# A change to a kernel

A Trainium2 kernel in Tile. Each change is traced through the code before it is run; then its result is given, and at the end why.

## The inputs

From the reference program:

~~~python
D_MODEL = 2048
BATCH = 1
SEQ = 256
DEPTH = 1
DIFF_WIDTH = D_MODEL // 2
SB_WIDTH = D_MODEL - DIFF_WIDTH
DIFF_QK_DIM = 64
DIFF_V_DIM = 2 * DIFF_QK_DIM
DIFF_HEADS = DIFF_WIDTH // DIFF_V_DIM
SB_HEAD_DIM = 128
SB_HEADS = SB_WIDTH // SB_HEAD_DIM
D_FF = 4 * D_MODEL
ROPE_THETA = 500000.0
ROPE_FRACTION_DEN = 4
BLOCK_Q = 128
NORM_EPS = 1e-6
NEG_INF = -1e30
PROJ_SPLITS = (
    2 * DIFF_HEADS * DIFF_QK_DIM,
    2 * DIFF_HEADS * DIFF_QK_DIM,
    DIFF_HEADS * DIFF_V_DIM,
    SB_HEADS * SB_HEAD_DIM,
    SB_HEADS * SB_HEAD_DIM,
    SB_HEADS * SB_HEAD_DIM,
)
PROJ_WIDTH = sum(PROJ_SPLITS)
kernel_name = "hymba_diff_stickbreaking_hybrid"
_first_inputs = setup_inputs
_narrow_inputs = setup_inputs
_drawn_inputs = setup_inputs
def setup_inputs(seed: int = 0) -> dict:
    key = jax.random.key(seed)
    ks = jax.random.split(key, 16)
    f32 = jnp.float32
    def normal(k, shape, scale):
        return jax.random.normal(k, shape, f32) * scale
    return {
        "x": normal(ks[0], (BATCH, SEQ, D_MODEL), 1.0),
        "ln1": 1.0 + normal(ks[1], (DEPTH, D_MODEL), 0.02),
        "w_in": normal(ks[2], (DEPTH, D_MODEL, PROJ_WIDTH), D_MODEL ** -0.5),
        "lambda_q1": normal(ks[3], (DEPTH, DIFF_QK_DIM), 0.1),
        "lambda_k1": normal(ks[4], (DEPTH, DIFF_QK_DIM), 0.1),
        "lambda_q2": normal(ks[5], (DEPTH, DIFF_QK_DIM), 0.1),
        "lambda_k2": normal(ks[6], (DEPTH, DIFF_QK_DIM), 0.1),
        "diff_head_norm": 1.0 + normal(ks[7], (DEPTH, DIFF_V_DIM), 0.02),
        "sb_head_norm": 1.0 + normal(ks[8], (DEPTH, SB_HEAD_DIM), 0.02),
        "w_out": normal(ks[9], (DEPTH, DIFF_WIDTH + SB_WIDTH, D_MODEL), (DIFF_WIDTH + SB_WIDTH) ** -0.5),
        "ln2": 1.0 + normal(ks[10], (DEPTH, D_MODEL), 0.02),
        "w_mlp_in": normal(ks[11], (DEPTH, D_MODEL, D_FF), D_MODEL ** -0.5),
        "w_mlp_out": normal(ks[12], (DEPTH, D_FF, D_MODEL), 0.2 * D_FF ** -0.5),
        "ln_f": 1.0 + normal(ks[13], (D_MODEL,), 0.02),
    }
def setup_inputs(seed=0):
    import zlib
    import numpy as np
    out = dict(_first_inputs(seed))
    spreads = {}
    factors = {'ln1': 2.785,
     'lambda_q1': 4.798,
     'lambda_k1': 3.482,
     'lambda_q2': 8.0,
     'diff_head_norm': 6.236,
     'sb_head_norm': 5.155,
     'ln2': 8.0,
     'ln_f': 2.775}
    for name, (base, spread) in spreads.items():
        noise = np.random.default_rng([zlib.crc32(name.encode()), seed]).standard_normal(out[name].shape)
        drawn = base * np.exp(spread * noise) if base else spread * noise
        out[name] = jnp.asarray(drawn.astype(out[name].dtype))
    for name, factor in factors.items():
        out[name] = (out[name] * factor).astype(out[name].dtype)
    return out
def setup_inputs(seed=0):
    out = dict(_narrow_inputs(seed))
    wider = {'lambda_q2': 12.0, 'diff_head_norm': 3.85, 'sb_head_norm': 3.8, 'ln_f': 3.12}
    for name, times in wider.items():
        mean = out[name].mean()
        out[name] = (mean + times * (out[name] - mean)).astype(out[name].dtype)
    return out
def setup_inputs(seed=0):
    import zlib
    import numpy as np
    out = dict(_drawn_inputs(seed))
    spreads = {}
    factors = {'lambda_q2': 6.33}
    for name, (base, spread) in spreads.items():
        noise = np.random.default_rng([zlib.crc32(name.encode()), seed]).standard_normal(out[name].shape)
        drawn = base * np.exp(spread * noise) if base else spread * noise
        out[name] = jnp.asarray(drawn.astype(out[name].dtype))
    for name, factor in factors.items():
        out[name] = (out[name] * factor).astype(out[name].dtype)
    return out
~~~

## The kernel

This version passes the check below.

~~~python
import math
from collections import deque
from contextlib import ExitStack
import concourse.bass as bass
import concourse.tile as tile
from concourse import mybir
from concourse.masks import make_identity
from concourse._compat import with_exitstack
F32 = mybir.dt.float32
F32R = mybir.dt.float32r
BF16 = mybir.dt.bfloat16
AF = mybir.ActivationFunctionType
ALU = mybir.AluOpType
AX = mybir.AxisListType
PSUM = bass.MemoryType.PSUM
P = 128
S = 256
D = 2048
DFF = 4 * D
NT = S // P
KT = D // P
NB = 512
CK = 4
HK = 2
HG = 4
EPS = 1e-6
TINY = 1e-36
NEG = -1e30
BIG = 2.0 ** 95
FMAX = 3.4028235e38
LN_IN = 2.0 ** -32
LN_OUT = -16.0 * math.log(2.0)
LAM_INIT = 0.8 - 0.6 * math.exp(-0.3 * 0)
W_BUFS = 3
S_BUFS = 4
START_ORDER = "x0 c0 x1 c1 m0 x2 c2 m1 c3 x3 m2 x4 c4 m3 c5 x5 m4 x6 c6 m5 c7 x7 m6"
WARM0, WARM1 = 5, 4
AHEAD = 3
@with_exitstack
def tile_hybrid_layer(
    ctx: ExitStack,
    tc: tile.TileContext,
    x: bass.AP,
    ln1: bass.AP,
    w_in: bass.AP,
    lambda_q1: bass.AP,
    lambda_k1: bass.AP,
    lambda_q2: bass.AP,
    lambda_k2: bass.AP,
    diff_head_norm: bass.AP,
    sb_head_norm: bass.AP,
    w_out: bass.AP,
    ln2: bass.AP,
    w_mlp_in: bass.AP,
    w_mlp_out: bass.AP,
    ln_f: bass.AP,
    rope: bass.AP,
    out: bass.AP,
):
    nc = tc.nc
    nc.scalar.preload_act_table_set("natural_log_exp_and_others")
    cpool = ctx.enter_context(tc.tile_pool(name="cpool", bufs=1))
    wpool = ctx.enter_context(tc.tile_pool(name="wpool", bufs=W_BUFS))
    spool = ctx.enter_context(tc.tile_pool(name="spool", bufs=S_BUFS))
    apool = ctx.enter_context(tc.tile_pool(name="apool", bufs=16))
    tiny = ctx.enter_context(tc.tile_pool(name="tiny", bufs=4))
    x_v = x[0].rearrange("(t p) c -> p t c", p=P)
    xt = [cpool.tile([P, NT, NB], F32, tag=f"x{nb}", name=f"x{nb}") for nb in range(4)]
    rows1 = cpool.tile([KT, P], F32, name="rows1")
    rows2 = cpool.tile([KT + 2, P], F32, name="rows2")
    lamv = cpool.tile([P, 4, 64], F32, name="lamv")
    rope_t = cpool.tile([P, NT, 2, 16], F32, name="rope_t")
    def small_loads():
        nc.sync.dma_start(rows2[0:KT, :], ln2[0].rearrange("(k p) -> k p", p=P))
        nc.sync.dma_start(rows2[KT:KT + 1, :], diff_head_norm)
        nc.sync.dma_start(rows2[KT + 1:KT + 2, :], sb_head_norm)
        nc.sync.dma_start(rope_t, rope)
        for i, l in enumerate((lambda_q1, lambda_k1, lambda_q2, lambda_k2)):
            nc.sync.dma_start(lamv[:, i, :], l[0].partition_broadcast(P))
    idle = cpool.tile([P, NB], BF16, name="idle")
    nc.vector.memset(idle, 0.0)
    ident = cpool.tile([P, P], F32, name="ident")
    make_identity(nc, ident)
    one_c = cpool.tile([P, 1], F32, name="one_c")
    nc.vector.memset(one_c, 1.0)
    eps_c = cpool.tile([P, 1], F32, name="eps_c")
    nc.vector.memset(eps_c, EPS * LN_IN)
    lnout_c = cpool.tile([P, 1], F32, name="lnout_c")
    nc.vector.memset(lnout_c, LN_OUT)
    three_c = cpool.tile([P, 1], F32, name="three_c")
    nc.vector.memset(three_c, 3.0)
    dmask = cpool.tile([P, 2 * P], F32, name="dmask")
    smask = cpool.tile([P, 2 * P], F32, name="smask")
    nc.gpsimd.memset(dmask, 0.0)
    nc.gpsimd.memset(smask, 0.0)
    for seg in (0, 1):
        for mask, base in ((dmask, 0), (smask, -1)):
            sl = mask[:, seg * P:(seg + 1) * P]
            nc.gpsimd.affine_select(out=sl, in_=sl, compare_op=ALU.is_ge, fill=NEG,
                                    base=base, pattern=[[-1, P]], channel_multiplier=1)
    def rsqrt_mean(ss, n, width, name, r, eps=EPS, most=FMAX):
        v = tiny.tile([P, n], F32, tag=f"v{n}", name=f"v_{name}")
        nc.vector.tensor_scalar(v, ss, 1.0 / width, eps, op0=ALU.mult, op1=ALU.add)
        nc.vector.tensor_scalar(v, v, TINY, BIG, op0=ALU.max, op1=ALU.min)
        lv = tiny.tile([P, n], F32, tag=f"lv{n}", name=f"lv_{name}")
        nc.scalar.activation(lv, v, AF.Ln, scale=LN_IN)
        r0 = tiny.tile([P, n], F32, tag=f"r0{n}", name=f"r0_{name}")
        nc.scalar.activation(r0, lv, AF.Exp, scale=-0.5, bias=lnout_c)
        a = tiny.tile([P, n], F32, tag=f"a{n}", name=f"a_{name}")
        nc.vector.scalar_tensor_tensor(a, v, -0.5, r0, op0=ALU.mult, op1=ALU.mult)
        nc.vector.tensor_tensor(a, a, r0, op=ALU.mult)
        nc.vector.scalar_tensor_tensor(a, a, 1.5, r0, op0=ALU.add, op1=ALU.mult)
        nc.vector.scalar_tensor_tensor(r, ss, most, a, op0=ALU.is_le, op1=ALU.mult)
    def split_pair(dst, ps, g, per_kt):
        if per_kt:
            for j in range(HK):
                nc.scalar.activation(dst[:, j, 0, :], ps[:, j * S:(j + 1) * S], AF.Copy, scale=g[:, j:j + 1])
            for j in range(HK):
                nc.vector.scalar_tensor_tensor(dst[:, j, 1, :], ps[:, j * S:(j + 1) * S], g[:, j:j + 1],
                                               dst[:, j, 0, :].bitcast(F32),
                                               op0=ALU.mult, op1=ALU.subtract)
        else:
            pv = ps.rearrange("p (k s) -> p k s", k=HK)
            nc.scalar.activation(dst[:, :, 0, :], pv, AF.Copy, scale=g)
            nc.vector.scalar_tensor_tensor(dst[:, :, 1, :], pv, g,
                                           dst[:, :, 0, :].bitcast(F32),
                                           op0=ALU.mult, op1=ALU.subtract)
    jobs = []
    chunks = []
    def add_chunk(view, products, after=None, pools=None):
        c = len(chunks)
        chunks.append(view)
        nh = CK // HK
        for h in range(nh):
            jobs.append((c, h, products, after if h == nh - 1 else None, pools))
    wt = {}
    sp = {}
    mlp = {"n": 0}
    state = {"dma": 0, "conv": 0, "job": 0, "ahead": AHEAD}
    def issue_dma():
        c = state["dma"]
        if c < len(chunks):
            pool = mlp["w"] if "w" in mlp and c % 2 else wpool
            t = pool.tile([P, CK, NB], F32, tag="w", name=f"w{c}")
            if c == 0:
                for h in range(2):
                    cs = slice(h * S, (h + 1) * S)
                    nc.sync.dma_start(xt[0][:, :, cs], x_v[:, :, cs])
                    if h == 0:
                        nc.sync.dma_start(rows1, ln1[0].rearrange("(k p) -> k p", p=P))
                    nc.sync.dma_start(t[:, h * HK:(h + 1) * HK, :], chunks[0][:, h * HK:(h + 1) * HK, :])
            else:
                if c < len(xt):
                    nc.sync.dma_start(xt[c], x_v[:, :, c * NB:(c + 1) * NB])
                step = HK if c == 1 else CK
                for k in range(0, CK, step):
                    ks = slice(k, k + step)
                    nc.sync.dma_start(t[:, ks, :], chunks[c][:, ks, :])
            if c == 3:
                small_loads()
            wt[c] = t
            state["dma"] += 1
    def issue_conv():
        i = state["conv"]
        if i >= len(jobs):
            return
        c, h, _, _, pools = jobs[i]
        state["conv"] += 1
        if c is None:
            return
        w = wt[c][:, h * HK:(h + 1) * HK, :]
        pool = mlp["split"] if "split" in mlp and i % 3 == 2 else spool
        ph, pl = pools or ((pool, "wh"), (pool, "wl"))
        wh = ph[0].tile([P, HK, NB], F32R, tag=ph[1], name=f"wh{i}")
        for j in (range(HK) if i == 0 else (slice(0, HK),)):
            state["wh"] = nc.scalar.copy(wh[:, j], w[:, j])
        wl = pl[0].tile([P, HK, NB], F32R, tag=pl[1], name=f"wl{i}")
        for j in (range(HK) if i == 0 else (slice(0, HK),)):
            state["wl"] = nc.vector.tensor_tensor(wl[:, j], w[:, j], wh[:, j].bitcast(F32), op=ALU.subtract)
        sp[i] = (wh, wl)
        if h == CK // HK - 1:
            del wt[c]
            issue_dma()
    side = deque()
    hooks = {}
    def tick(n=2):
        for task in list(side)[:n]:
            try:
                next(task)
            except StopIteration:
                side.remove(task)
    def run_jobs(upto, nside=3):
        while state["job"] < upto:
            i = state["job"]
            if i in hooks:
                hooks[i]()
            while state["conv"] < min(i + 1 + state["ahead"], len(jobs)):
                issue_conv()
            c, h, products, after, _ = jobs[i]
            products(h, *sp.pop(i, (None, None)))
            if after is not None:
                after()
            tick(nside)
            if n_proj <= i < n_out0:
                tick(nside)
            state["job"] += 1
    def products_acc(get_acc, act, k0, first, last):
        def f(h, wh, wl):
            acc = get_acc()
            for j in range(HK):
                kt = k0 + h * HK + j
                a = act(kt)
                for t in range(NT):
                    st = slice(t * P, (t + 1) * P)
                    s0 = first and h == 0 and j == 0
                    s1 = last and h == CK // HK - 1 and j == HK - 1
                    nc.tensor.matmul(acc[t], a[:, 0, st], wh[:, j, :], start=s0, stop=False)
                    nc.tensor.matmul(acc[t], a[:, 0, st], wl[:, j, :], start=False, stop=False)
                    state["mm"] = nc.tensor.matmul(acc[t], a[:, 1, st], wh[:, j, :], start=False, stop=s1)
        return f
    xs = [None] * (KT // HK)
    mixT = [None] * (KT // HK)
    def act_xs(kt):
        return xs[kt // HK][:, kt % HK]
    def act_mix(kt):
        while mixT[kt // HK] is None:
            tick()
        return mixT[kt // HK][:, kt % HK]
    ps_acc = ctx.enter_context(tc.tile_pool(name="ps_acc", bufs=4, space=PSUM))
    ps_tp = ctx.enter_context(tc.tile_pool(name="ps_tp", bufs=1, space=PSUM))
    attn = ExitStack()
    ap_ = attn.enter_context(tc.tile_pool(name="attn", bufs=2))
    ps_sc = attn.enter_context(tc.tile_pool(name="ps_sc", bufs=1, space=PSUM))
    ps_o = attn.enter_context(tc.tile_pool(name="ps_o", bufs=1, space=PSUM))
    def norm_columns(rows, n, name):
        gps = ps_sc.tile([P, n], F32, tag="sc", name=f"ps_{name}")
        nc.tensor.transpose(gps, rows, ident[:n, :n])
        g = cpool.tile([P, n], F32, name=name)
        nc.vector.tensor_copy(g, gps)
        return g
    gT = {}
    def keep_clock_up(n, name):
        warm = ps_acc.tile([P, NB], F32, tag="acc", name=f"warm_{name}")
        for _ in range(n):
            nc.tensor.matmul(warm, idle[:, :P], idle, start=True, stop=True)
    ghd = cpool.tile([P, 1], F32, name="ghd")
    lamc = cpool.tile([P, 2], F32, name="lamc")
    epsc = cpool.tile([P, 1], F32, name="epsc")
    mostc = cpool.tile([P, 1], F32, name="mostc")
    ss1 = cpool.tile([P, NT, 4], F32, name="ss1")
    rstd1 = cpool.tile([P, NT], F32, name="rstd1")
    rstd_dq = cpool.tile([P, NT], F32, name="rstd_dq")
    rstd_sq = cpool.tile([P, NT], F32, name="rstd_sq")
    def sumsq(dst, src, name):
        junk = cpool.tile([P, NB], F32, tag="junk", name=f"junk_{name}")
        nc.scalar.activation(junk, src, AF.Square, accum_out=dst)
    def x_pair(p2):
        if p2 == 0:
            gT[1] = norm_columns(rows1, KT, "g1T")
        pool, tag = ((ps_tp, "tp"), (ps_o, "o"))[p2 % 2]
        tp = pool.tile([P, HK * S], F32, tag=tag, name=f"xtp{p2}")
        for j in range(HK):
            kt = p2 * HK + j
            for t in range(NT):
                nc.tensor.transpose(tp[:, j * S + t * P:j * S + (t + 1) * P],
                                    xt[kt // 4][:, t, (kt % 4) * P:(kt % 4 + 1) * P], ident)
        if p2 == 0:
            keep_clock_up(WARM1, "b")
        xs[p2] = apool.tile([P, HK, 2, S], F32R, tag="act", name=f"xs{p2}")
        split_pair(xs[p2], tp, gT[1][:, p2 * HK:(p2 + 1) * HK], True)
    def x_norm():
        for nb in range(4):
            for t in range(NT):
                sumsq(ss1[:, t, nb:nb + 1], xt[nb][:, t, :], f"x{nb}{t}")
        ss1t = tiny.tile([P, NT], F32, tag="sst", name="ss1t")
        nc.vector.tensor_reduce(ss1t, ss1, axis=AX.X, op=ALU.add)
        rsqrt_mean(ss1t, NT, D, "rstd1", rstd1)
        nc.vector.tensor_scalar_mul(rstd_dq, rstd1, 64.0 ** -0.5)
        nc.vector.tensor_scalar_mul(rstd_sq, rstd1, 128.0 ** -0.5)
    def parameters():
        g = norm_columns(rows2, KT + 2, "g2T")
        gT[2] = g
        nc.vector.tensor_scalar_mul(ghd, g[:, KT:KT + 1], 1.0 - LAM_INIT)
        lamp = cpool.tile([P, 2, 64], F32, name="lamp")
        nc.vector.tensor_tensor(lamp, lamv[:, 0::2, :], lamv[:, 1::2, :], op=ALU.mult)
        lams = cpool.tile([P, 2], F32, name="lams")
        nc.vector.tensor_reduce(lams, lamp, axis=AX.X, op=ALU.add)
        lame = cpool.tile([P, 2], F32, name="lame")
        nc.scalar.activation(lame, lams, AF.Exp)
        neglam = cpool.tile([P, 1], F32, name="neglam")
        nc.vector.scalar_tensor_tensor(neglam, lame[:, 1:2], -LAM_INIT, lame[:, 0:1],
                                       op0=ALU.add, op1=ALU.subtract)
        size = cpool.tile([P, 1], F32, name="lamsize")
        nc.vector.scalar_tensor_tensor(size, neglam, -1.0, neglam, op0=ALU.mult, op1=ALU.max)
        nc.vector.tensor_scalar_max(size, size, 1.0)
        c = lamc[:, 0:1]
        nc.vector.reciprocal(c, size)
        nc.vector.tensor_tensor(lamc[:, 1:2], neglam, c, op=ALU.mult)
        nc.vector.scalar_tensor_tensor(epsc, c, EPS, c, op0=ALU.mult, op1=ALU.mult)
        nc.vector.scalar_tensor_tensor(mostc, c, FMAX, c, op0=ALU.mult, op1=ALU.mult)
    def x_norm_parameters():
        with ExitStack() as st:
            st.enter_context(tc.issue_after(state["wh"].ins))
            st.enter_context(tc.issue_after(state["wl"].ins))
            st.enter_context(tc.issue_after(state["mm"].ins))
            x_norm()
            parameters()
    hooks[KT // HK - 1] = x_norm_parameters
    def turn(dst, bl, src, engines):
        for t in range(NT):
            nc.vector.transpose(bl[:, t].rearrange("p f (k b) -> p f k b", b=32),
                                src[t].rearrange("p (k f a) -> p f k a", k=4, f=4))
        dv = dst.rearrange("p (t i) k b -> p t i (k b)", t=NT)
        for i in range(4):
            for f in range(4):
                engines[(i * 4 + f) % len(engines)].dma_start(
                    dv[f * 32:(f + 1) * 32, :, i, :], bl[i * 32:(i + 1) * 32, :, f, :])
    grp = {}
    def prep_task(kind):
        src = grp[kind, "src"]
        bl = ap_.tile([P, NT, 4, 4 * 32], F32, tag="bl", name=f"bl_{kind}", bufs=1)
        if kind[0] == "d":
            rotary(src, bl)
        yield
        turned = src.rearrange("p t c -> p (t c)").rearrange("p (i k b) -> p i k b", k=HG, b=32)
        turn(turned, bl, [src[:, t, :] for t in range(NT)], [nc.gpsimd, nc.sync])
        for _ in range(4):
            yield
        dst = ap_.tile([P, HG, S], F32, tag="qkT", name=f"T_{kind}", bufs=4)
        nc.scalar.copy(dst.rearrange("p k (i b) -> p k i b", b=32), turned.rearrange("p i k b -> p k i b"))
        grp[kind] = dst
    def rotary(src, scratch):
        v = src.rearrange("p t (g c) -> p t g c", c=64)
        cs = rope_t[:, :, 0:1, :]
        sn = rope_t[:, :, 1:2, :]
        ro = scratch[:, 0, 0:2, :].rearrange("p t (g c) -> p t g c", c=16)
        rs = scratch[:, 0, 2:4, :].rearrange("p t (g c) -> p t g c", c=16)
        for t in range(NT):
            nc.vector.tensor_tensor(ro[:, t, :, 0:8], v[:, t, :, 8:16],
                                    sn[:, t, :, 0:8].broadcast_to([P, 8, 8]), op=ALU.mult)
            nc.vector.tensor_tensor(ro[:, t, :, 8:16], v[:, t, :, 0:8],
                                    sn[:, t, :, 8:16].broadcast_to([P, 8, 8]), op=ALU.mult)
            nc.vector.tensor_tensor(rs[:, t], v[:, t, :, 0:16],
                                    cs[:, t].broadcast_to([P, 8, 16]), op=ALU.mult)
            nc.vector.tensor_tensor(v[:, t, :, 0:16], ro[:, t], rs[:, t], op=ALU.add)
    def finish_pair(o, g, kt2, name, **norm):
        ov = o.rearrange("p (g c) -> p g c", c=P)
        sq = ap_.tile([P, 4, P], F32, tag="sq", name=f"sq_{name}", bufs=1)
        nc.scalar.activation(sq, ov, AF.Square)
        ss = tiny.tile([P, 4], F32, tag="hss", name=f"hss_{name}")
        nc.vector.tensor_reduce(ss, sq, axis=AX.X, op=ALU.add)
        r = tiny.tile([P, 4], F32, tag="hr", name=f"hr_{name}")
        rsqrt_mean(ss, 4, P, name, r, **norm)
        on = ap_.tile([P, 4, P], F32, tag="on", name=f"on_{name}", bufs=1)
        nc.vector.tensor_tensor(on, ov, r.unsqueeze(2).broadcast_to([P, 4, P]), op=ALU.mult)
        yield
        tp = ps_tp.tile([P, 2 * S], F32, tag="tp", name=f"mtp_{name}")
        for i in range(4):
            nc.tensor.transpose(tp[:, i * P:(i + 1) * P], on[:, i, :], ident)
        yield
        mixT[kt2] = apool.tile([P, HK, 2, S], F32R, tag="act", name=f"mixT{kt2}")
        split_pair(mixT[kt2], tp, g, False)
    def diff_task(gi):
        while f"dk{gi}" not in grp:
            yield
        qT, kT = grp[f"dq{gi}"], grp[f"dk{gi}"]
        wTs = {}
        done = 0
        def values(h):
            v = grp[f"dv{gi}", "src"]
            nm, wT = wTs.pop(h)
            if h % 2 == 0:
                wTs["o"] = ps_o.tile([P, 512], F32, tag="o", name=f"o_{nm}")
            o = wTs["o"]
            pv_products(o, h, [wT[:, S:S + P]], [wT[:, 0:P], wT[:, P:S]], v)
            if h % 2 == 1:
                yield
                yield from finish_pair(o, ghd, (gi * HG + h) // 2, nm, eps=epsc, most=mostc)
        for h in range(HG):
            nm = f"d{gi}{h}"
            sc = ps_sc.tile([P, 2, 512], F32, tag="sc", name=f"sc_{nm}")
            for cs, qs, ks, last in ((slice(0, S), slice(P, S), slice(0, S), False),
                                     (slice(S, S + P), slice(0, P), slice(0, P), True)):
                for m in range(2):
                    dm = slice(m * 64, (m + 1) * 64)
                    nc.tensor.matmul(sc[:, m, cs], qT[dm, h, qs], kT[dm, h, ks],
                                     start=not last, stop=last, skip_group_check=True)
            yield
            nc.vector.tensor_tensor(sc[:, :, P:3 * P], sc[:, :, P:3 * P],
                                    dmask.unsqueeze(1).broadcast_to([P, 2, 2 * P]), op=ALU.add)
            nm4 = tiny.tile([P, 2, 2], F32, tag="nmax", name=f"nmax_{nm}")
            nc.vector.tensor_reduce(nm4[:, 1, :], sc[:, :, 0:S], axis=AX.X, op=ALU.max, negate=True)
            nc.vector.tensor_reduce(nm4[:, 0, :], sc[:, :, S:S + P], axis=AX.X, op=ALU.max, negate=True)
            e = ap_.tile([P, 2, 3 * P], F32, tag="e", name=f"e_{nm}", bufs=2)
            es = tiny.tile([P, 2, 2], F32, tag="es", name=f"es_{nm}")
            segs = {1: slice(0, S), 0: slice(S, S + P)}
            for qt in (1, 0):
                for m in range(2):
                    nc.scalar.activation(e[:, m, segs[qt]], sc[:, m, segs[qt]], AF.Exp,
                                         bias=nm4[:, qt, m:m + 1],
                                         accum_out=es[:, qt, m:m + 1])
            er = tiny.tile([P, 2, 2], F32, tag="er", name=f"er_{nm}")
            nc.vector.reciprocal(er, es)
            nc.vector.tensor_tensor(er, er, lamc.unsqueeze(1).broadcast_to([P, 2, 2]), op=ALU.mult)
            w = e[:, 0, :]
            for qt in (1, 0):
                s = segs[qt]
                nc.vector.tensor_scalar_mul(e[:, 1, s], e[:, 1, s], er[:, qt, 1:2])
                nc.vector.scalar_tensor_tensor(w[:, s], w[:, s], er[:, qt, 0:1], e[:, 1, s],
                                               op0=ALU.mult, op1=ALU.add)
            yield
            tp = ps_tp.tile([P, 2 * S], F32, tag="tp", name=f"wtp_{nm}")
            for i in range(3):
                nc.tensor.transpose(tp[:, i * P:(i + 1) * P], w[:, i * P:(i + 1) * P], ident)
            wT = ap_.tile([P, 3 * P], F32, tag="wT", name=f"wT_{nm}", bufs=4)
            nc.scalar.copy(wT, tp[:, :3 * P])
            wTs[h] = (nm, wT)
            yield
            if (f"dv{gi}", "src") in grp:
                yield from values(done)
                done += 1
        while (f"dv{gi}", "src") not in grp:
            yield
        while done < HG:
            yield from values(done)
            done += 1
    def pv_products(o, h, lhs0, lhs1, v):
        for qt, lhs in ((0, lhs0), (1, lhs1)):
            c0 = ((h % 2) * 2 + qt) * P
            for kb, l in enumerate(lhs):
                nc.tensor.matmul(o[:, c0:c0 + P], l, v[:, kb, h * P:(h + 1) * P],
                                 start=kb == 0, stop=kb == len(lhs) - 1)
    def sb_task(gi):
        while f"sk{gi}" not in grp:
            yield
        qT, kT = grp[f"sq{gi}"], grp[f"sk{gi}"]
        for hp in range(HG // 2):
            nm = f"s{gi}{hp}"
            sc = ps_sc.tile([P, 2, 512], F32, tag="sc", name=f"sc_{nm}")
            for hh in range(2):
                h = hp * 2 + hh
                nc.tensor.matmul(sc[:, hh, 0:S], qT[:, h, P:S], kT[:, h, 0:S],
                                 start=True, stop=False, skip_group_check=True)
                nc.tensor.matmul(sc[:, hh, S:S + P], qT[:, h, 0:P], kT[:, h, 0:P],
                                 start=False, stop=True, skip_group_check=True)
            yield
            nc.vector.tensor_tensor(sc[:, :, P:3 * P], sc[:, :, P:3 * P],
                                    smask.unsqueeze(1).broadcast_to([P, 2, 2 * P]), op=ALU.add)
            z = sc[:, :, :3 * P]
            t = ap_.tile([P, 2, 3 * P], F32, tag="e", name=f"t_{nm}", bufs=2)
            nc.scalar.activation(t, z, AF.Abs)
            nc.scalar.activation(t, t, AF.Exp, scale=-1.0)
            nc.scalar.activation(t, t, AF.Ln, bias=one_c)
            u = ap_.tile([P, 2, 3 * P], F32, tag="th", name=f"u_{nm}", bufs=1)
            nc.scalar.activation(u, z, AF.Relu)
            yield
            a = ap_.tile([P, 2, 3 * P], F32, tag="tl", name=f"a_{nm}", bufs=1)
            for hh in range(2):
                for s in (slice(0, S), slice(S, S + P)):
                    nc.vector.tensor_tensor_scan(a[:, hh, s][:, ::-1], u[:, hh, s][:, ::-1], t[:, hh, s][:, ::-1],
                                                 0.0, op0=ALU.add, op1=ALU.add)
            nc.vector.tensor_tensor(a, z, a, op=ALU.subtract)
            nc.scalar.activation(a, a, AF.Exp)
            yield
            while (f"sv{gi}", "src") not in grp:
                yield
            v = grp[f"sv{gi}", "src"]
            o = ps_o.tile([P, 512], F32, tag="o", name=f"o_{nm}")
            aT2 = ap_.tile([P, 2, 3 * P], F32, tag="th", name=f"aT_{nm}", bufs=1)
            for hh in range(2):
                tp = ps_tp.tile([P, 2 * S], F32, tag="tp", name=f"atp_{nm}{hh}")
                for i in range(3):
                    nc.tensor.transpose(tp[:, i * P:(i + 1) * P], a[:, hh, i * P:(i + 1) * P], ident)
                aT = aT2[:, hh, :]
                nc.scalar.copy(aT, tp[:, :3 * P])
                yield
                pv_products(o, hp * 2 + hh, [aT[:, S:S + P]], [aT[:, 0:P], aT[:, P:S]], v)
            yield
            yield from finish_pair(o, gT[2][:, KT + 1:KT + 2], KT // HK // 2 + (gi * HG + hp * 2) // 2, nm)
    cols = {"dq": 0, "dk": 1024, "dv": 2048, "sq": 3072, "sk": 4096, "sv": 5120}
    order = "dq0 dk0 dv0 sq0 sk0 sv0 dq1 dk1 sq1 sk1 sv1 dv1".split()
    def proj_block(kind):
        c0 = cols[kind[:2]] + int(kind[2]) * NB
        acc = {}
        def get_acc():
            if not acc:
                for t in range(NT):
                    acc[t] = ps_acc.tile([P, NB], F32, tag="acc", name=f"acc_{kind}{t}")
            return acc
        def after():
            isv = kind[1] == "v"
            dst = ap_.tile([P, NT, NB], F32, tag="v" if isv else "qk", name=f"src_{kind}",
                           bufs=2)
            sc_ = {"dq": rstd_dq, "sq": rstd_sq}.get(kind[:2], rstd1)
            for t in range(NT):
                nc.scalar.activation(dst[:, t, :], acc[t], AF.Copy, scale=sc_[:, t:t + 1])
            grp[kind, "src"] = dst
            if not isv:
                side.append(prep_task(kind))
            if kind[:2] == "dk":
                side.append(diff_task(int(kind[2])))
            if kind[:2] == "sk":
                side.append(sb_task(int(kind[2])))
        for c in range(KT // CK):
            view = w_in[0, c * CK * P:(c + 1) * CK * P, c0:c0 + NB].rearrange("(k p) n -> p k n", p=P)
            add_chunk(view, products_acc(get_acc, act_xs, c * CK, c == 0, c == KT // CK - 1),
                      after if c == KT // CK - 1 else None)
    for kind in order:
        proj_block(kind)
    n_proj = len(jobs)
    oacc = {}
    def get_oacc(nb):
        def f():
            if nb not in oacc:
                oacc[nb] = [ps_acc.tile([P, NB], F32, tag="acc", name=f"oacc{nb}{t}") for t in range(NT)]
            return oacc[nb]
        return f
    ss2 = cpool.tile([P, NT, 4], F32, name="ss2")
    xs2 = [None] * (KT // HK)
    def x2_task(nb):
        x2T = mlp["sb"].tile([P, NT * 4, 4, 32], F32, tag="hT", name=f"x2T{nb}", bufs=1)
        bl = mlp["sb"].tile([P, NT, 4, 4 * 32], F32, tag="bl", name=f"x2bl{nb}", bufs=1)
        turn(x2T, bl, [xt[nb][:, t, :] for t in range(NT)], [nc.sync, nc.gpsimd])
        yield
        yield
        for p2 in range(nb * 2, nb * 2 + 2):
            xs2[p2] = apool.tile([P, HK, 2, S], F32R, tag="act", name=f"xs2_{p2}")
            hi = [xs2[p2][:, j, 0, :].rearrange("p (i b) -> p i b", b=32) for j in range(HK)]
            lo = [xs2[p2][:, j, 1, :].rearrange("p (i b) -> p i b", b=32) for j in range(HK)]
            for j in range(HK):
                k, g = p2 % 2 * HK + j, gT[2][:, p2 * HK + j:p2 * HK + j + 1]
                nc.scalar.activation(hi[j], x2T[:, :, k, :], AF.Copy, scale=g)
            for j in range(HK):
                k, g = p2 % 2 * HK + j, gT[2][:, p2 * HK + j:p2 * HK + j + 1]
                nc.vector.scalar_tensor_tensor(lo[j], x2T[:, :, k, :], g, hi[j].bitcast(F32),
                                               op0=ALU.mult, op1=ALU.subtract)
            yield
    def oafter(nb):
        def f():
            for t in range(NT):
                nc.vector.tensor_tensor(xt[nb][:, t, :], xt[nb][:, t, :], oacc[nb][t], op=ALU.add)
            side.append(x2_task(nb))
            for t in range(NT):
                sumsq(ss2[:, t, nb:nb + 1], xt[nb][:, t, :], f"x2{nb}{t}")
        return f
    def out_chunk(nb, c, first, last):
        view = w_out[0, c * CK * P:(c + 1) * CK * P, nb * NB:(nb + 1) * NB].rearrange("(k p) n -> p k n", p=P)
        add_chunk(view, products_acc(get_oacc(nb), act_mix, c * CK, first, last),
                  oafter(nb) if last else None)
    ready = (0, 2, 3, 1)
    for c0, c1 in ((0, 2), (2, 3), (3, 4)):
        for nb in (0, 1):
            for i in range(c0, c1):
                out_chunk(nb, ready[i], i == 0, i == len(ready) - 1)
        if c1 == 3:
            n_out0 = len(jobs)
    for nb in (2, 3):
        for c in range(KT // CK):
            out_chunk(nb, c, c == 0, c == KT // CK - 1)
    n_out = len(jobs)
    def act_xs2(kt):
        while xs2[kt // HK] is None:
            tick()
        return xs2[kt // HK][:, kt % HK]
    def bank(name):
        i = mlp["n"] % 7
        mlp["n"] += 1
        pool = mlp["ps"] if i < 3 else ps_acc
        return pool.tile([P, NB], F32, tag="acc", name=name)
    FQ = 4
    FG = DFF // FQ // NB
    aT = {}
    ss3 = cpool.tile([P, NT, 5], F32, name="ss3")
    rs2 = {}
    def in_group(q, g):
        f0 = (q * FG + g) * NB
        acc = {}
        def get_acc():
            if not acc:
                for t in range(NT):
                    acc[t] = bank(f"ia{q}{g}{t}")
            return acc
        def turn_task():
            hT = mlp["sb"].tile([P, NT * 4, 4, 32], F32, tag="hT", name=f"hT{q}{g}", bufs=1)
            bl = mlp["sb"].tile([P, NT, 4, 4 * 32], F32, tag="bl", name=f"bl{q}{g}", bufs=1)
            turn(hT, bl, [acc[t] for t in range(NT)], [nc.sync, nc.gpsimd])
            yield
            nc.vector.scalar_tensor_tensor(hT, hT, 0.0, hT, op0=ALU.max, op1=ALU.mult)
            for kk in range(2):
                pair = apool.tile([P, HK, 2, S], F32R, tag="act", name=f"aT{q}{g}{kk}")
                s = hT[:, :, kk * 2:kk * 2 + 2, :].rearrange("p i k b -> p k i b")
                hi = pair[:, :, 0, :].rearrange("p k (i b) -> p k i b", b=32)
                lo = pair[:, :, 1, :].rearrange("p k (i b) -> p k i b", b=32)
                nc.scalar.copy(hi, s)
                nc.vector.tensor_tensor(lo, s, hi.bitcast(F32), op=ALU.subtract)
                aT[q, g * 2 + kk] = pair
                yield
        def after():
            side.append(turn_task())
            tick(1)
        for c in range(KT // CK):
            view = w_mlp_in[0, c * CK * P:(c + 1) * CK * P, f0:f0 + NB].rearrange("(k p) n -> p k n", p=P)
            add_chunk(view, products_acc(get_acc, act_xs2, c * CK, c == 0, c == KT // CK - 1),
                      after if c == KT // CK - 1 else None)
    def out_group(q, nb):
        acc = {}
        def get_acc():
            if not acc:
                for t in range(NT):
                    acc[t] = bank(f"ma{q}{nb}{t}")
            return acc
        def act(kt):
            while (q, kt // 2) not in aT:
                tick()
            return aT[q, kt // 2][:, kt % 2]
        def after():
            for t in range(NT):
                residual(nb, t, acc[t], slice(0, NB))
                if q == FQ - 1:
                    square_sum(nb, t, slice(0, NB), nb)
                    nc.vector.tensor_tensor(xt[nb][:, t, :], xt[nb][:, t, :],
                                            lnf_t[:, nb * NB:(nb + 1) * NB], op=ALU.mult)
        r0 = q * (DFF // FQ)
        views = [w_mlp_out[0, r0 + c * CK * P:r0 + (c + 1) * CK * P,
                           nb * NB:(nb + 1) * NB].rearrange("(k p) n -> p k n", p=P)
                 for c in range(KT // CK)]
        if (q, nb) != (FQ - 1, 3):
            for c in range(KT // CK):
                add_chunk(views[c], products_acc(get_acc, act, c * CK, c == 0, c == KT // CK - 1),
                          after if c == KT // CK - 1 else None)
            return
        kept = {}
        half = NB // 2
        def passes(o, t, cs, kt, w):
            a = act(kt)
            wh, wl = w
            st = slice(t * P, (t + 1) * P)
            j = kt % HK
            nc.tensor.matmul(o, a[:, 0, st], wh[:, j, cs], start=kt == 0, stop=False)
            nc.tensor.matmul(o, a[:, 0, st], wl[:, j, cs], start=False, stop=False)
            nc.tensor.matmul(o, a[:, 1, st], wh[:, j, cs], start=False, stop=kt == KT - 1)
        def first_token_tile(c):
            def f(h, wh, wl):
                kept[c * (CK // HK) + h] = (wh, wl)
                for j in range(HK):
                    passes(get_acc()[0], 0, slice(0, NB), c * CK + h * HK + j, (wh, wl))
            return f
        def first_done():
            residual(nb, 0, acc[0], slice(0, NB))
            base = square_base(0, nb)
            square_sum(nb, 0, slice(0, NB), nb)
            finish_tokens(0, base)
        def second_token_tile(hc):
            def f(h, wh, wl):
                o = acc[1] if hc == 0 else bank("ma_last")
                cs = slice(hc * half, (hc + 1) * half)
                for kt in range(KT):
                    passes(o[:, :half], 1, cs, kt, kept[kt // HK])
                residual(nb, 1, o[:, :half], cs)
                if hc == 1:
                    base = square_base(1, nb + 1)
                square_sum(nb, 1, cs, nb + hc)
                if hc == 1:
                    finish_tokens(1, base)
            return f
        act_tag = (apool, "act")
        for c in range(KT // CK):
            add_chunk(views[c], first_token_tile(c), first_done if c == KT // CK - 1 else None,
                      (act_tag, act_tag) if c < 2 else None)
        for hc in range(2):
            jobs.append((None, 0, second_token_tile(hc), None, None))
    def residual(nb, t, acc, cs):
        y = xt[nb][:, t, cs]
        nc.vector.scalar_tensor_tensor(y, acc, rs2["r"][:, t:t + 1], y, op0=ALU.mult, op1=ALU.add)
    def square_sum(nb, t, cs, i):
        y = xt[nb][:, t, cs]
        junk = cpool.tile([P, NB], F32, tag="junk", name=f"junk3{nb}{t}{i}")
        nc.scalar.activation(junk[:, cs], y, AF.Square, accum_out=ss3[:, t, i:i + 1])
    def square_base(t, n):
        b = tiny.tile([P, 1], F32, tag="sqb", name=f"sqb{t}")
        nc.vector.tensor_reduce(b, ss3[:, t, 0:n], axis=AX.X, op=ALU.add)
        return b
    def finish_tokens(t, base):
        last = ss3[:, t, 3 + t:4 + t]
        vm = tiny.tile([P, 1], F32, tag="fvm", name=f"fvm{t}")
        nc.vector.tensor_scalar(vm, last, base, BIG, op0=ALU.add, op1=ALU.min)
        lv = tiny.tile([P, 1], F32, tag="flv", name=f"flv{t}")
        nc.scalar.activation(lv, vm, AF.Ln, bias=eps_c, scale=LN_IN / D)
        r0 = tiny.tile([P, 1], F32, tag="fr0", name=f"fr0{t}")
        nc.scalar.activation(r0, lv, AF.Exp, scale=-0.5, bias=lnout_c)
        v = tiny.tile([P, 1], F32, tag="fv", name=f"fv{t}")
        nc.vector.tensor_scalar(v, vm, 1.0 / D, EPS, op0=ALU.mult, op1=ALU.add)
        ok = tiny.tile([P, 1], F32, tag="fok", name=f"fok{t}")
        nc.vector.tensor_scalar(ok, last, base, FMAX, op0=ALU.add, op1=ALU.is_le)
        nc.vector.tensor_scalar_mul(ok, ok, -0.5)
        a = tiny.tile([P, 1], F32, tag="fa", name=f"fa{t}")
        nc.vector.tensor_tensor(a, v, r0, op=ALU.mult)
        nc.vector.scalar_tensor_tensor(a, a, r0, three_c, op0=ALU.mult, op1=ALU.subtract)
        rf = cpool.tile([P, 1], F32, tag=f"rf{t}", name=f"rf{t}")
        nc.vector.scalar_tensor_tensor(rf, a, r0, ok, op0=ALU.mult, op1=ALU.mult)
        o_v = out[0, t * P:(t + 1) * P, :]
        h = NB // 2
        pieces = [(nc.vector, 0, 0, h), (nc.scalar, 1, 0, NB), (nc.vector, 0, h, NB), (nc.vector, 2, 0, NB),
                  (nc.vector, 3, 0, NB)]
        for eng, nb, c0, c1 in pieces:
            y = xt[nb][:, t, c0:c1]
            cs = slice(nb * NB + c0, nb * NB + c1)
            if nb == 3:
                nc.vector.scalar_tensor_tensor(y, y, rf, lnf_t[:, cs], op0=ALU.mult, op1=ALU.mult)
            elif eng is nc.scalar:
                nc.scalar.activation(y, y, AF.Copy, scale=rf)
            else:
                nc.vector.tensor_scalar_mul(y, y, rf)
            (nc.scalar if eng is nc.scalar else nc.sync).dma_start(o_v[:, cs], y)
    for q in range(FQ):
        for g in range(FG):
            in_group(q, g)
        for nb in range(4):
            out_group(q, nb)
    for _ in range(W_BUFS):
        issue_dma()
    with tc.manual_schedule(engines={mybir.EngineType.PE, mybir.EngineType.Activation, mybir.EngineType.DVE}):
        state["ahead"] = 0
        keep_clock_up(WARM0, "a")
        for step in START_ORDER.split():
            {"x": x_pair, "c": lambda i: issue_conv(), "m": lambda i: run_jobs(i + 1)}[step[0]](int(step[1]))
    state["ahead"] = AHEAD
    run_jobs(n_out0)
    while any(m is None for m in mixT):
        tick()
    attn.close()
    mlp["sb"] = ctx.enter_context(tc.tile_pool(name="mlp_sb", bufs=3))
    mlp["ps"] = ctx.enter_context(tc.tile_pool(name="mlp_ps", bufs=3, space=PSUM))
    lnf_t = mlp["sb"].tile([P, D], F32, tag="lnf", name="lnf_t", bufs=1)
    nc.sync.dma_start(lnf_t, ln_f.partition_broadcast(P))
    mlp["w"] = ctx.enter_context(tc.tile_pool(name="mlp_w", bufs=W_BUFS))
    gap = ctx.enter_context(tc.tile_pool(name="mlp_gap", bufs=1))
    gap.tile([P, 352], F32, name="mlp_gap")
    mlp["split"] = ctx.enter_context(tc.tile_pool(name="mlp_split", bufs=2))
    for _ in range(W_BUFS):
        issue_dma()
    state["ahead"] = AHEAD + 2
    run_jobs(n_out)
    ss2t = cpool.tile([P, NT], F32, name="ss2t")
    nc.vector.tensor_reduce(ss2t, ss2, axis=AX.X, op=ALU.add)
    rr2 = cpool.tile([P, NT], F32, name="rr2")
    nc.vector.tensor_scalar(rr2, ss2t, 1.0 / D, EPS, op0=ALU.mult, op1=ALU.add)
    nc.vector.reciprocal(rr2, rr2)
    rs2["r"] = rr2
    run_jobs(len(jobs))
def _rope_table():
    import numpy as np
    inv = np.float32(500000.0) ** (-np.arange(0, 16, 2, dtype=np.float32) / np.float32(16))
    ang = np.arange(S, dtype=np.float32)[:, None] * inv.astype(np.float32)[None, :]
    c, s = np.cos(ang.astype(np.float64)), np.sin(ang.astype(np.float64))
    t = np.stack([np.concatenate([c, c], 1), np.concatenate([-s, s], 1)], 1).astype(np.float32)
    return np.ascontiguousarray(t.reshape(NT, P, 2, 16).transpose(1, 0, 2, 3))
_INS = ['x', 'ln1', 'w_in', 'lambda_q1', 'lambda_k1', 'lambda_q2', 'lambda_k2', 'diff_head_norm',
        'sb_head_norm', 'w_out', 'ln2', 'w_mlp_in', 'w_mlp_out', 'ln_f']
_OUTS = [((1, 256, 2048), 'float32')]
def kernel(**inputs):
    import numpy as _np
    import concourse.bacc as _bacc
    import concourse.tile as _tile
    from concourse import mybir as _mybir
    from concourse.bass_utils import run_bass_kernel_spmd as _run
    nc = _bacc.Bacc("TRN2", target_bir_lowering=False, num_devices=1)
    arrays, args = {}, []
    tensors = [(name, inputs[name]) for name in _INS] + [("rope", _rope_table())]
    for name, a in tensors:
        a = _np.ascontiguousarray(a)
        arrays[f"in_{name}_dram"] = a
        args.append(nc.dram_tensor(f"in_{name}_dram", a.shape, _mybir.dt.from_np(a.dtype), kind="ExternalInput").ap())
    for i, (shape, dtype) in enumerate(_OUTS):
        dt = _mybir.dt.from_np(_np.dtype(dtype))
        args.append(nc.dram_tensor(f"out_{i}_dram", shape, dt, kind="ExternalOutput").ap())
    with _tile.TileContext(nc, schedule_with_timeline_sim=True) as tc:
        tile_hybrid_layer(tc, *args)
    r = _run(nc, [arrays], core_ids=[0])
    got = tuple(r.results[0][f"out_{i}_dram"] for i in range(len(_OUTS)))
    return got[0]
~~~

## The check

Each version is built for the chip and then run in the instruction-level simulator with its race detector on. The run must end, and the outputs must be finite and agree with the reference within bounds. A version can fail by a data race, a semaphore race, a deadlock, NaN or inf, wrong values, a read of memory that it has not written, or a refusal by the build. The simulator fills memory that was never written with NaN and refuses most reads of bytes that still belong to an earlier tile. Tile gives a tile its slot at its first write; tiles of one tag take their slots in the order in which the code first writes them, while other ready work may be reordered; a deadlock over slots is found when the kernel is built. The race detector takes semaphore waits and drains, with what follows from them, as order. Queue order serves between TensorE's matmuls and transposes, except in the row-tile case below; on another engine it does not order a compute instruction's write after an earlier compute instruction's read, whatever the distance. It also counts as data races, when nothing orders them, two engines on one PSUM bank and 32-partition quadrant, reads included; two matmuls from different row tiles of one tiling mode into one bank and quadrant; and two Pool instructions in which different Q7 cores both read or both write the same 16 partitions, the cores being counted from each operand's start partition. A wait on an engine's compute instruction covers its earlier compute instructions. Most reads of SBUF or PSUM bytes last written under another tensor's name are refused, padding included.

## Change 1, to the kernel above

~~~diff
--- before.py
+++ after.py
@@ -478,7 +478,7 @@
             yield
             yield from finish_pair(o, gT[2][:, KT + 1:KT + 2], KT // HK // 2 + (gi * HG + hp * 2) // 2, nm)
     cols = {"dq": 0, "dk": 1024, "dv": 2048, "sq": 3072, "sk": 4096, "sv": 5120}
-    order = "dq0 dk0 dv0 sq0 sk0 sv0 dq1 dk1 sq1 sk1 sv1 dv1".split()
+    order = "sq0 sk0 sv0 sq1 sk1 sv1 dq0 dk0 dv0 dq1 dk1 dv1".split()
     def proj_block(kind):
         c0 = cols[kind[:2]] + int(kind[2]) * NB
         acc = {}
@@ -547,7 +547,7 @@
         view = w_out[0, c * CK * P:(c + 1) * CK * P, nb * NB:(nb + 1) * NB].rearrange("(k p) n -> p k n", p=P)
         add_chunk(view, products_acc(get_oacc(nb), act_mix, c * CK, first, last),
                   oafter(nb) if last else None)
-    ready = (0, 2, 3, 1)
+    ready = (2, 3, 0, 1)
     for c0, c1 in ((0, 2), (2, 3), (3, 4)):
         for nb in (0, 1):
             for i in range(c0, c1):
~~~

### Trace

1. Hunk 1: `order` becomes sq0 sk0 sv0 sq1 sk1 sv1 dq0 dk0 dv0 dq1 dk1 dv1. It touches, among other things, job numbering, SBUF tags `qk`, `v`, `bl`, `qkT`, `e`, `th`, `tl`, `wT`, `sq`, `on`, and PSUM tags `acc`, `sc`, `o`, `tp`. Hunk 2: `ready` becomes (2, 3, 0, 1). It touches the k-chunk order of `out_chunk` for nb 0 and 1, the start/stop flags, and the reads of `mixT`.

2. Does the first block still find its inputs? Each kind has 4 chunks of 2 jobs. START_ORDER runs jobs 0..6, now sq0 at column 3072. `hooks[7]` fires before job 7's products and runs `x_norm` and `parameters`, which write `rstd_sq` and `gT[2]`. `after()` then picks `"sq": rstd_sq`, already traced. The matmuls and conversions are shape-identical to dq0's. Closed.

3. Projection ends are now sq0 7, sk0 15, sv0 23, sq1 31, sk1 39, sv1 47, dq0 55, dk0 63, dv0 71, dq1 79, dk1 87, dv1 95. `prep_task` takes six ticks: sq0 at 7..12, sk0 at 15..20. `sb_task(0)` is appended at 15 and finds "sk0" at 20, since the prep stands before it in `side`.

4. sb0 by hand: scores at 20, mask and Ln at 21, scan at 22. At 23 `after()` has stored sv0, so the transposes go out. `pv_products` runs at 24 and 25, `finish_pair` over 26..28. The hp=1 scores come at 28, and its products at 32 and 33, ending at 36. sb1 starts at 44, meets sv1 at 47, and ends at 60. `mixT[4..7]` are all set by then.

5. diff0 is appended at 63, and prep dk0 ends at 68. h0 scores 68, softmax 69, `wT` 70. At 71 dv0 is present, so `values(0)` runs and the h1 scores follow. `values(1)` at 74, split at 77, `values(2)` at 80, `values(3)` at 83, end at 86. `mixT[0]` and `mixT[1]` are set.

6. diff1: prep dk1 runs 87..92, scores at 92, `values(0)` at 95 with dv1. Jobs 96..107 tick twice, since `n_proj <= i < n_out0`. `values(1)` at 97, `values(2)` at 100, `values(3)` at 101, end at 103. `mixT[2]` and `mixT[3]` exist before any out job needs chunk 1.

7. Could a ring want a slot before its old readers are in the code? `v` bufs=2: dv0 at 71 takes sv0's slot, last read at 33; dv1 at 95 takes sv1's, last read before 60. `qk` bufs=2: sq1 at 31 follows sq0's copy at 12; dk1 at 87 follows dk0's at 68. `qkT` bufs=4: dq0's at 60 follows sq0's last scores at 28; dq1's at 84 follows sq1's at 52; dk1's at 92 follows sk1's. No cycle appears.

8. Shared bufs=1 tags: can one task take `o` while another holds it half filled? The intervals are 20..36, 44..60, 68..86 and 92..103, disjoint, so `o`, `tp`, `sc`, `th` and `tl` never interleave between heads of two tasks. `wT` (4) holds at most two.

9. Hunk 2: chunk c reads `mixT[2c]` and `mixT[2c+1]`. Jobs 96..103 use chunks 2 and 3 (sb0, sb1), 104..107 chunk 0, 108..111 chunk 1. The view and the activation share the same `c`, so weight rows and mix columns still pair. `first` is i==0 (chunk 2) and `last` is i==3 (chunk 1): one start and one stop per accumulator. Each `oacc` tile fills a 2 KiB bank, so a start clears no other group's bits, given the zero region the Trainium skill's PSUM page states. Four `acc` banks serve nb 0 and 1.

10. `oafter(0)` comes at job 109, past n_out0=108, so `mlp["sb"]` exists when x2_task runs. `act` bufs=16 still holds 8 xs and 8 mixT; xs is last read at 95, before xs2.

11. Values: only the fp32 sum order in the out projection moves. Tags and sizes are unchanged, so space does not grow, and no operand form is new.

12. Forecast: nothing found fails. The riskiest new access is chunk 0 and 1 reading late diff results, closed by `while mixT[kt // HK] is None: tick()` and by diff1 ending at job 103. A pass is expected.

Verdict before the run: it passes the check (chance of passing: 92 in 100).

### Result

The version passed the check.

## Why change 1 passed

A near version deadlocked:

~~~text
DeadlockException: Deadlock detected!
Tile o_d10_2753 (needed by I-2754, InstMatmult from kernel.py::431) is waiting for a slot of tag 'o' of pool 'ps_o' (bufs=1); all of that tag's slots are held by o_s11_2712.
Tile wh110_3023 (needed by I-3024, InstTensorCopy from kernel.py::176) is waiting for a slot of tag 'wh' of pool 'spool' (bufs=4); all of that tag's slots are held by wh105_2937, wh107_2971, wh108_2989, wh109_3005.
Tile w58_3060 (needed by I-3061, InstDMACopy from kernel.py::158) is waiting for a slot of tag 'w' of pool 'wpool' (bufs=3); all of that tag's slots are held by w55_2941, w56_2975, w57_3009.
[cut]
~~~

From that version to this one:

~~~diff
--- before.py
+++ after.py
@@ -479,5 +479,5 @@
             yield from finish_pair(o, gT[2][:, KT + 1:KT + 2], KT // HK // 2 + (gi * HG + hp * 2) // 2, nm)
     cols = {"dq": 0, "dk": 1024, "dv": 2048, "sq": 3072, "sk": 4096, "sv": 5120}
-    order = "dq0 dk0 dv0 sq0 sk0 sv0 sq1 sk1 dq1 dk1 sv1 dv1".split()
+    order = "sq0 sk0 sv0 sq1 sk1 sv1 dq0 dk0 dv0 dq1 dk1 dv1".split()
     def proj_block(kind):
         c0 = cols[kind[:2]] + int(kind[2]) * NB
@@ -548,5 +548,5 @@
         add_chunk(view, products_acc(get_oacc(nb), act_mix, c * CK, first, last),
                   oafter(nb) if last else None)
-    ready = (0, 2, 3, 1)
+    ready = (2, 3, 0, 1)
     for c0, c1 in ((0, 2), (2, 3), (3, 4)):
         for nb in (0, 1):
~~~

The easiest break is the single bank of `ps_o`, tag `o`. Both `sb_task` and `diff_task` fill one `o` tile in two `pv_products` calls, and for `sb_task` a `yield` lies between them. A second task that first writes an `o` tile in that gap waits for a slot whose holder still has a write and its reads later in the code. That wait alone is no deadlock, since ready later work may be reordered; it becomes one where the holder's reads in turn wait for the second task.

The near version's `order` had `sq1 sk1 dq1 dk1 sv1 dv1`. There sb1 starts at job 68, then stalls at `while (f"sv{gi}", "src") not in grp` until 87. diff1 starts at 84 and saves its heads until dv1 ends at 95. In the first tick of job 96, sb1 writes the first half of `o_s11`; diff1, next in `side`, writes `o_d10`. diff1's `finish_pair` first writes its tile of tag `sq` (`bufs=1`) in the second tick of job 96, and sb1's does so only in job 97. Tiles of one tag are first written in code order, so the reads that would free `o_s11` likely stand behind diff1's `sq` tile, which needs `o_d10`; this closing link is inferred from the code. The message shows that pair: `o_d10` waits, `o_s11` holds the slot. The `wh` and `w` waits are likely the blockage spreading.

The `order` line now puts each sv or dv directly after its sk or dk. sb1 ends at 60 and diff0 starts at 68; diff0 ends at 86 and diff1 starts at 92. The held slot comes from `bufs=1` in the code and from the message; the message lines shown do not print what keeps `o_s11` from finishing. The edit to `ready` only reorders the k-chunks of nb 0 and 1. With it, chunk 1, which needs diff1's `mixT[2]` and `mixT[3]`, is still last.

The trace in hindsight. The forecast was right. Step 8 decided it, on the tick counts of steps 4 to 6. Recounting gives the same intervals, 20..36, 44..60, 68..86 and 92..103, and the same `values` jobs, 71, 74, 77 (split), 80, 83 and 95, 97, 100, 101. The ring checks of step 7 and the job ranges 96..103, 104..107, 108..111 of step 9 also hold. Step 12 named the late diff results as the riskiest access; the near run points at tag `o` instead, which step 8 had closed. The result settles the doubts over slots, at the build, and over the changed sum order, in the simulator only; on the chip, not run.

To carry over. When a change reorders blocks that start or feed coroutine tasks, count each task's ticks to its stalls, and check that no other task first writes a tile of a shared `bufs=1` tag while one task is between the two halves of its own tile.
